# A change to a kernel

A Trainium2 kernel in Tile. Each change is traced through the code before it is run; then its result is given, and at the end why.

## The inputs

From the reference program:

~~~python
D_MODEL = 1024
BATCH = 1
SEQ = 256
DEPTH = 2
HEAD_DIM = 64
A_HEADS = 6
A_KV_HEADS = 2
B_HEADS = 6
C_HEADS = 4
C_KV_HEADS = 2
MIX_WIDTH = HEAD_DIM * (A_HEADS + B_HEADS + C_HEADS)
PROJ_WIDTHS = (A_HEADS * HEAD_DIM, A_KV_HEADS * HEAD_DIM, A_KV_HEADS * HEAD_DIM,
               B_HEADS * HEAD_DIM, B_HEADS * HEAD_DIM, B_HEADS * HEAD_DIM,
               C_HEADS * HEAD_DIM, C_KV_HEADS * HEAD_DIM, C_KV_HEADS * HEAD_DIM)
PROJ_WIDTH = sum(PROJ_WIDTHS)
ROPE_THETA = 10000.0
GRID_W = 64
Q_BLOCK = 128
DILATED_PATTERNS = ((128, 1), (512, 4), (2048, 16))
LOCAL_HALF_WINDOW = 128
LOCAL_BLOCK = 128
PEER_HEADS = 8
N_KEYS = 128
N_EXPERTS = N_KEYS * N_KEYS
PEER_TOPK = 16
PEER_DK = 128
PEER_CHUNK = 128
NORM_EPS = 1e-6
NEG_INF = -1e30
ATTN_SCALE = HEAD_DIM ** -0.5
kernel_name = "hybrid_parallel_heads_peer_encoder"
_drawn_inputs = setup_inputs
def setup_inputs(seed: int = 0) -> dict:
    key = jax.random.key(seed)
    ks = jax.random.split(key, 12)
    f32 = jnp.float32
    nrm = lambda k, shape: jax.random.normal(k, shape, dtype=f32)
    return {
        "x": nrm(ks[0], (BATCH, SEQ, D_MODEL)),
        "attn_norm": 1.0 + 0.02 * nrm(ks[1], (DEPTH, D_MODEL)),
        "w_in": nrm(ks[2], (DEPTH, D_MODEL, PROJ_WIDTH)) * D_MODEL ** -0.5,
        "qk_gain": 1.0 + 0.02 * nrm(ks[3], (DEPTH, 3, 2, HEAD_DIM)),
        "sink_logits": 0.5 * nrm(ks[4], (DEPTH, C_HEADS)),
        "out_norm": 1.0 + 0.02 * nrm(ks[5], (DEPTH, MIX_WIDTH)),
        "w_out": nrm(ks[6], (DEPTH, MIX_WIDTH, D_MODEL)) * MIX_WIDTH ** -0.5,
        "ffn_norm": 1.0 + 0.02 * nrm(ks[7], (DEPTH, D_MODEL)),
        "peer_wq": nrm(ks[8], (DEPTH, D_MODEL, PEER_HEADS * PEER_DK)) * D_MODEL ** -0.5,
        "peer_keys": nrm(ks[9], (DEPTH, PEER_HEADS, 2, N_KEYS, PEER_DK // 2)) * (PEER_DK // 2) ** -0.5,
        "peer_u": nrm(ks[10], (DEPTH, N_EXPERTS, D_MODEL)) * D_MODEL ** -0.5,
        "peer_v": nrm(ks[11], (DEPTH, N_EXPERTS, D_MODEL)) * PEER_HEADS ** -0.5,
    }
def setup_inputs(seed=0):
    import zlib
    import numpy as np
    out = dict(_drawn_inputs(seed))
    spreads = {}
    factors = {'sink_logits': 8.0}
    for name, (base, spread) in spreads.items():
        noise = np.random.default_rng([zlib.crc32(name.encode()), seed]).standard_normal(out[name].shape)
        drawn = base * np.exp(spread * noise) if base else spread * noise
        out[name] = __import__('jax').numpy.asarray(drawn.astype(out[name].dtype))
    for name, factor in factors.items():
        out[name] = (out[name] * factor).astype(out[name].dtype)
    return out
~~~

## The kernel

This version passes the check below. Parts that the changes do not touch are left out, as marked.

~~~python
import math
from contextlib import ExitStack
import concourse.bass as bass
import concourse.tile as tile
from concourse import mybir
from concourse._compat import with_exitstack
F32 = mybir.dt.float32
I32 = mybir.dt.int32
BF = mybir.dt.bfloat16
U32 = mybir.dt.uint32
AF = mybir.ActivationFunctionType
OP = mybir.AluOpType
# ... lines 13 to 18 stand in the diff
C_ID = 0
C_IO = 128
C_BB = 144
C_BC = 656
# ... lines 23 to 42 stand in the diff
    CI = cp.tile([128, C_BB], F32, name="CI")
    ident = CI[:, C_ID:C_ID + 128]
    iota = CI[:, C_IO:C_IO + 16]
    biasB = CON[:, 0:512].rearrange("p (b k) -> p b k", b=2)
    biasC = CON[:, 512:1024].rearrange("p (b k) -> p b k", b=2)
    tab = CON[:, 1024:1536].rearrange("p (b t d) -> p b t d", b=2, t=4)
# ... lines 49 to 56 stand in the diff
    FG = cp.tile([128, 1024], F32, name="FG")
    GA = cp.tile([128, 24], F32, name="GA")
    SK = cp.tile([128, 4], F32, name="SK")
# ... lines 60 to 88 stand in the diff
            nc.sync.dma_start(GA, gains[l])
        g = QG[l] = big(f"qkg{l}")
        nc.sync.dma_start(g[:, :768], qkg[l].partition_broadcast(128))
    def load_late(l):
        nc.sync.dma_start(KEYS, keys[l])
        nc.sync.dma_start(SK, sinks[l].partition_broadcast(128))
        nc.sync.dma_start(FG, ffn_gain[l].partition_broadcast(128))
    def rope_tables(l):
        gv = QG[l][:, :768].rearrange("p (w s d) -> p w s d", w=2, s=6)
        for b in range(2):
            for m in range(3):
                for w in range(2):
                    t = 2 * (m > 0) + w
                    nc.vector.tensor_tensor(
                        out=RT[:, b, w, 2 * m:2 * m + 2, :], in0=gv[:, w, 2 * m:2 * m + 2, :],
                        in1=tab[:, b, t:t + 1, :].to_broadcast([128, 2, 64]), op=OP.mult)
                    nc.vector.tensor_scalar(RT[:, b, w, 2 * m, :], RT[:, b, w, 2 * m, :],
                                            0.125, None, OP.mult)
    def rsqrt(a, n, name, tag="rs_r"):
        t = sp.tile([128, n], I32, tag="rs_i", name=f"{name}_i")
        w = sp.tile([128, n], F32, tag="rs_w", name=f"{name}_w")
        h = sp.tile([128, n], F32, tag="rs_h", name=f"{name}_h")
        r = sp.tile([128, n], F32, tag=tag, name=f"{name}_r")
        nc.vector.tensor_scalar(t, a.bitcast(I32), 1, None, OP.logical_shift_right)
        nc.vector.tensor_scalar(h, a, -0.5, None, OP.mult)
        nc.vector.tensor_scalar(t, t, -1.0, float(0x5F3759DF), OP.mult, OP.add)
        src = t.bitcast(F32)
        for _ in range(3):
# ... lines 117 to 122 left out
            src = r
        return r
    def rms_of(src, name, tag="rs_r"):
        sq = big(f"{name}_sq")
        ss = sp.tile([128, 2], F32, tag="ss", name=f"{name}_ss")
        for z in range(2):
            nc.scalar.activation(sq[:, z * 512:(z + 1) * 512], src[:, z * 512:(z + 1) * 512], AF.Square,
                                 scale=1.0 / 32, accum_out=ss[:, z:z + 1])
        nc.vector.tensor_scalar(ss[:, 0:1], ss[:, 0:1], ss[:, 1:2], EPS, OP.add, OP.add)
        return rsqrt(ss[:, 0:1], 1, name, tag)
    def transposes(src, n, dst_evac, name):
        for j0 in range(0, n, 4):
            m = min(4, n - j0)
            p = ps(f"{name}_{j0}")
            for j in range(m):
                nc.tensor.transpose(p[:, j * 128:(j + 1) * 128],
                                    src[:, (j0 + j) * 128:(j0 + j + 1) * 128], ident)
            dst_evac(j0, m, p[:, :m * 128].rearrange("p (j t) -> p j t", t=128))
    HT = {}
    RH = {}
    def norm_h(l, b):
        h = big(f"hT{l}{b}")
        HT[l, b] = h.rearrange("p (k t) -> p k t", k=8)
        def ev(j0, m, p):
            nc.vector.tensor_tensor(out=HT[l, b][:, j0:j0 + m, :], in0=p,
                                    in1=GA[:, j0:j0 + m].unsqueeze(2).to_broadcast([128, m, 128]),
                                    op=OP.mult)
        transposes(X[:, b, :], 8, ev, f"hTp{l}{b}")
        RH[l, b] = rms_of(X[:, b, :], f"h{l}{b}", f"rh{b}")
    def qk_rope(raw, h0, nh, groups, b, name):
        cs = slice(h0 * 64, (h0 + nh) * 64)
        rawv = raw[:, cs].rearrange("p (h d) -> p h d", d=64)
        t1 = big(f"{name}_t1")
        t2 = big(f"{name}_t2")
        a1 = t1[:, :nh * 64].rearrange("p (h d) -> p h d", d=64)
# ... lines 158 to 168 stand in the diff
            q = 2 if s < 2 else 1
            e = 32 // q
            for c in range(q):
                for z in range(2):
                    o = c * 32 + z * e
                    i = c * 32 + (1 - z) * e
# ... lines 175 to 211 stand in the diff
    def keys_t(l, b, j0, j1):
        p = ps(f"kT{l}{b}{j0}")[:, :(j1 - j0) * 128]
        for j in range(j0, j1):
            nc.tensor.transpose(p[:, (j - j0) * 128:(j - j0 + 1) * 128],
                                KRAW[l, b][:, j * 128:(j + 1) * 128], ident)
        nc.scalar.activation(KT[:, j0:j1, b * 128:(b + 1) * 128], p.rearrange("p (j t) -> p j t", t=128), AF.Copy)
    QRAW = {}
    def proj_q(l, b):
        raw = QRAW[l, b] = big(f"qraw{l}{b}")
# ... lines 221 to 237 stand in the diff
        transposes(raw, 8, ev, f"qT{l}{b}")
        yield
    def pair_info(p):
        if p < 3:
            return 0, [(p + 3 * s, s) for s in range(2)]
        if p < 6:
            return 1, [(2 * (p - 3) + s, 2 + 2 * (p - 3) + s) for s in range(2)]
        return 2, [(p - 6 + 2 * s, 8 + s) for s in range(2)]
    KTILE = [0, 0, 0, 1, 2, 3, 4, 4]
# ... lines 247 to 258 stand in the diff
        def scores(g):
            SC[g] = [ps(f"sc{l}{b}{g}{s}") for s in range(2)]
            for i in range(2):
                pr = 2 * g + i
                for s in range(2):
                    nc.tensor.matmul(SC[g][s][:, i * 256:(i + 1) * 256], QT[s * 64:(s + 1) * 64, pr, :],
                                     KT[s * 64:(s + 1) * 64, KTILE[pr], :], start=True, stop=True)
        def softmax(g):
            P = PR[g] = big(f"P{l}{b}{g}").rearrange("p (j k) -> p j k", j=4)
            m = sp.tile([128, 4], F32, tag="am", name=f"m{l}{b}{g}")
            nm = sp.tile([128, 4], F32, tag="anm", name=f"nm{l}{b}{g}")
            ls = sp.tile([128, 4], F32, tag="als", name=f"l{l}{b}{g}")
            src = {}
            for i in range(2):
                kind, _ = pair_info(2 * g + i)
                for s in range(2):
                    j = 2 * i + s
                    sv = SC[g][s][:, i * 256:(i + 1) * 256]
                    if kind == 0:
                        nc.vector.tensor_reduce(out=m[:, j:j + 1], in_=sv, axis=AX.X, op=OP.max)
                        src[j] = sv
                    else:
                        bias = (biasB if kind == 1 else biasC)[:, b, :]
                        nc.vector.tensor_tensor_reduce(out=P[:, j, :], in0=sv, in1=bias, scale=1.0,
                                                       scalar=NEG, op0=OP.add, op1=OP.max,
                                                       accum_out=m[:, j:j + 1])
# ... lines 285 to 288 left out
            for j in range(4):
                nc.scalar.activation(P[:, j, :], src[j], AF.Exp, bias=nm[:, j:j + 1], scale=1.0,
                                     accum_out=ls[:, j:j + 1])
# ... lines 292 to 297 left out
        def divide(g):
            P = PR[g]
# ... lines 300 to 305 left out
        def values(g):
            P = PR[g]
# ... lines 308 to 314 left out
        def pv(g):
# ... lines 316 to 321 left out
            for pair in zip(lo, hi):
                for t in range(2):
                    for o, mt, vh, j in pair:
                        nc.tensor.matmul(mix[mt // 4][o * 64:o * 64 + 64, mt % 4, :], V[:, t, vh * 64:(vh + 1) * 64],
                                         PTT[g][:, t, j, :], start=(t == 0), stop=(t == 1),
                                         skip_group_check=True)
        RM = {}
        def leave(g):
            m0, m1 = GROUPS[g]
            for a, e in ((m0, min(m1, 4)), (max(m0, 4), m1)):
                if a >= e:
                    continue
                src = mix[a // 4][:, a % 4:a % 4 + e - a, :]
                nc.vector.tensor_tensor(out=mT[:, a:e, :], in0=src,
                                        in1=GA[:, 8 + a:8 + e].unsqueeze(2).to_broadcast([128, e - a, 128]),
                                        op=OP.mult)
                nc.scalar.activation(sq[:, a:e, :], src, AF.Square)
        def project(g):
            m0, m1 = GROUPS[g]
            if idle and g == 0:
                pw = pa.tile([128, 1024], F32, tag="hm", name=f"wo{l}{b}{g}")
                pz = [pw[:, 0:512], pw[:, 512:1024]]
            else:
                pz = [ps(f"wo{l}{b}{g}{z}") for z in range(2)]
            def norm():
                t = ps(f"mss{l}{b}{g}")
                for m in range(m0, m1):
                    nc.tensor.matmul(t[:, 0:1], sq[:, m, :], ones, start=(m == m0), stop=(m == m1 - 1))
                ss = sp.tile([128, 1], F32, tag="mss", name=f"mssb{l}{b}{g}")
                nc.vector.tensor_scalar(ss, t[:, 0:1], 1.0 / (128 * (m1 - m0)), EPS, OP.mult, OP.add)
                return rsqrt(ss, 1, f"mr{l}{b}{g}")
            if g == 2:
# ... lines 354 to 360 stand in the diff
                yield
            for z in range(2):
                xs = X[:, b, z * 512:(z + 1) * 512]
                nc.vector.scalar_tensor_tensor(out=xs, in0=pz[z], scalar=r[:, 0:1], in1=xs,
# ... lines 365 to 376 stand in the diff
        if idle:
# ... lines 378 to 407 stand in the diff
        yield from project(2)
        h2t = big(f"h2T{l}{b}").rearrange("p (k t) -> p k t", k=8)
        H2T[l, b] = h2t
        def ev(j0, m, p):
            nc.vector.tensor_tensor(out=h2t[:, j0:j0 + m, :], in0=p,
                                    in1=GA[:, 16 + j0:16 + j0 + m].unsqueeze(2).to_broadcast([128, m, 128]),
                                    op=OP.mult)
        transposes(X[:, b, :], 8, ev, f"h2Tp{l}{b}")
        yield
        RF[l, b] = rms_of(X[:, b, :], f"f{l}{b}", f"rf{b}")
        yield
    def mixer_in(l, b):
        H2[l, b] = pa.tile([128, 1024], F32, tag="hm", name=f"h2p{l}{b}")
        for z in range(2):
# ... lines 422 to 431 stand in the diff
        yield
        for val, idx, src, scr in lists:
            nc.vector.match_replace(out=scr, in_to_replace=val[:, 0:8], in_values=src, imm_value=NEG)
        yield
        for val, idx, src, scr in lists:
            nc.vector.max(out=val[:, 8:16], in_=scr)
        yield
        for val, idx, src, scr in lists:
            nc.vector.max_index(out=idx[:, 0:8], in_max=val[:, 0:8], in_values=src)
        yield
        for val, idx, src, scr in lists:
            nc.vector.max_index(out=idx[:, 8:16], in_max=val[:, 8:16], in_values=scr)
        yield
    def route(l, b, h0, n):
        nm = f"{l}{b}{h0}"
        pq = ps(f"rq{nm}")
# ... lines 448 to 458 stand in the diff
            for p in range(2):
                nc.tensor.matmul(pk[p][:, hh * 128:(hh + 1) * 128], q2[p * 64:(p + 1) * 64, hh * 128:(hh + 1) * 128],
                                 KEYS[p * 64:(p + 1) * 64, h0 + hh, :], start=True, stop=True)
        for p in range(2):
            nc.scalar.activation(sS[:, p, :n * 128], pk[p][:, :n * 128], AF.Copy, scale=RF[l, b][:, 0:1])
        yield
        val = sp.tile([128, 2, 2, 16], F32, tag="rval", name=f"rv{nm}")[:, :, :n]
        idx = sp.tile([128, 2, 2, 16], U32, tag="ridx", name=f"ri{nm}")[:, :, :n]
        scr = sp.tile([128, 2, 128], F32, tag="rscr", name=f"rscr{nm}", bufs=1)
        pos = sp.tile([128, 2, 16], U32, tag="rpos", name=f"rpos{nm}")[:, :n]
        FX = {}
        for hh in range(n):
            yield from top16(*[(val[:, p, hh, :], idx[:, p, hh, :], sS[:, p, hh * 128:(hh + 1) * 128], scr[:, p, :])
                               for p in range(2)])
            FX[hh] = sp.tile([128, 2, 16, 16], BF, tag="fx", name=f"fx{nm}{hh}")
            for p in range(2):
                nc.scalar.activation(FX[hh][:, p], idx[:, p, hh, :].unsqueeze(2).to_broadcast([128, 16, 16]),
                                     AF.Copy, scale=128.0 if p == 0 else 1.0)
            c = sp.tile([128, 112], F32, tag="rc", name=f"rc{nm}{hh}")
            nc.vector.tensor_tensor(out=c[:, :64].rearrange("p (a b) -> p a b", a=4),
                                    in0=val[:, 0, hh, 0:4].unsqueeze(2).to_broadcast([128, 4, 16]),
                                    in1=val[:, 1, hh, :].unsqueeze(1).to_broadcast([128, 4, 16]), op=OP.add)
            nc.vector.tensor_tensor(out=c[:, 64:].rearrange("p (a b) -> p a b", a=12),
                                    in0=val[:, 0, hh, 4:16].unsqueeze(2).to_broadcast([128, 12, 4]),
# ... lines 483 to 490 left out
        nc.vector.tensor_scalar(ib, pos, 48.0, -48.0, OP.max, OP.add)
        nc.vector.tensor_scalar(ib, ib, 2, None, OP.logical_shift_right)
        yield
        nc.vector.tensor_tensor(out=aw, in0=ia, in1=ib, op=OP.max)
        nc.vector.tensor_copy(ab[:, 0], aw)
        t1 = sp.tile([128, 2, 16], F32, tag="rt1", name=f"rt1{nm}")[:, :n]
        nc.vector.tensor_scalar(t1, aw, 4.0, 48.0, OP.mult, OP.add)
        nc.vector.scalar_tensor_tensor(out=t1, in0=aw, scalar=16.0, in1=t1, op0=OP.mult, op1=OP.min)
        nc.vector.tensor_tensor(out=ab[:, 1], in0=pos, in1=t1, op=OP.subtract)
        yield
        cs = slice(16 * h0, 16 * (h0 + n))
        for hh in range(n):
            eq = sp.tile([128, 2, 16, 16], BF, tag="eq", name=f"eq{nm}{hh}", bufs=1)
            nc.vector.tensor_tensor(out=eq, in0=ab[:, :, hh, :].unsqueeze(2).to_broadcast([128, 2, 16, 16]),
                                    in1=iox.unsqueeze(1).to_broadcast([128, 2, 16, 16]), op=OP.is_equal)
            yield
            nc.vector.tensor_tensor(out=eq, in0=eq, in1=FX[hh], op=OP.mult)
            yield
            nc.vector.tensor_reduce(out=EF[l, b][:, 16 * (h0 + hh):16 * (h0 + hh) + 16],
                                    in_=eq.rearrange("p w x k -> p k (w x)"), axis=AX.X, op=OP.add)
            yield
        ei = sp.tile([128, 32], I32, tag="ei", name=f"ei{nm}", bufs=4)
        nc.vector.tensor_copy(ei[:, :16 * n], EF[l, b][:, cs])
        for hh in range(n):
# ... lines 515 to 569 stand in the diff
            for g in list(gens):
                if next(g, 0) == 0:
                    gens.remove(g)
    def chain(*gens):
        for g in gens:
            for _ in g:
                yield 1
    def once(f, *a):
        f(*a)
        yield 1
    def steps(gen, n):
        for _ in range(n):
            if next(gen, 0) == 0:
                return
    def rest(gen):
        for _ in gen:
            pass
    HEADS = ((0, 1), (1, 1), (2, 2), (4, 2), (6, 2))
# ... lines 588 to 683 stand in the diff
    con = np.zeros((128, C_END), np.float32)
    con[:, C_ID:C_ID + 128] = np.eye(128, dtype=np.float32)
    con[:, C_IO:C_IO + 16] = np.arange(16)
    k = np.arange(256)
    bB = np.zeros((128, 2, 256), np.float32)
    bC = np.zeros((128, 2, 256), np.float32)
    tab = np.zeros((128, 2, 4, 64), np.float32)
    e = np.arange(64)
    f64 = (10000.0 ** (-np.arange(0, 64, 2) / 64.0)).astype(np.float32)
    f32 = (10000.0 ** (-np.arange(0, 32, 2) / 32.0)).astype(np.float32)
    for b in range(2):
        q = (p + 128 * b)[:, None]
        d = np.abs(q - k[None, :])
        cnt = np.zeros((128, 256))
        for w, r in ((128, 1), (512, 4), (2048, 16)):
            half = w // (2 * r)
            cnt += (d % r == 0) & (d // r <= half)
        bB[:, b] = np.where(cnt > 0, np.log(np.maximum(cnt, 1)), -1e30)
        bC[:, b] = np.where(d <= 128, 0.0, -1e30)
        pos = (p + 128 * b).astype(np.float32)[:, None]
        row, col = np.floor(pos / 64), pos % 64
        angA = np.where(e[None, :] < 32, row, col).astype(np.float32) * f32[e % 16][None, :]
        ang1 = pos * f64[e % 32][None, :]
        sgA = np.where(e % 32 < 16, -1.0, 1.0)
        sg1 = np.where(e < 32, -1.0, 1.0)
        tab[:, b, 0] = np.cos(angA.astype(np.float64))
        tab[:, b, 1] = np.sin(angA.astype(np.float64)) * sgA
        tab[:, b, 2] = np.cos(ang1.astype(np.float64))
        tab[:, b, 3] = np.sin(ang1.astype(np.float64)) * sg1
    con[:, C_BB:C_BB + 512] = bB.reshape(128, 512)
    con[:, C_BC:C_BC + 512] = bC.reshape(128, 512)
    con[:, C_TAB:C_TAB + 512] = tab.reshape(128, 512)
    return con
def kernel(x, attn_norm, w_in, qk_gain, sink_logits, out_norm, w_out, ffn_norm, peer_wq, peer_keys,
           peer_u, peer_v):
    import numpy as np
    import concourse.bacc as _bacc
    from concourse.bass_utils import run_bass_kernel_spmd as _run
    A = [np.asarray(t) for t in (x, attn_norm, w_in, qk_gain, sink_logits, out_norm, w_out, ffn_norm,
                                 peer_wq, peer_keys, peer_u, peer_v)]
    x, attn_norm, w_in, qk_gain, sink_logits, out_norm, w_out, ffn_norm, peer_wq, peer_keys, peer_u, peer_v = A
    L = w_in.shape[0]
    b = np.cumsum([0, 384, 128, 128, 384, 384, 384, 256, 128, 128])
    qa, ka, va, qb, kb, vb, qc, kc, vc = [w_in[:, :, b[i]:b[i + 1]] for i in range(9)]
# ... lines 728 to 735 stand in the diff
                            ffn_norm.reshape(L, 8, 128).transpose(0, 2, 1)], axis=2)
    e = np.arange(64)
    swA, sw1 = e ^ 16, e ^ 32
    g = qk_gain.reshape(L, 6, 64)
# ... lines 740 to 750 stand in the diff
        feeds[f"in_{name}_dram"] = a
        args.append(nc.dram_tensor(f"in_{name}_dram", a.shape, mybir.dt.from_np(a.dtype), kind="ExternalInput").ap())
    args.append(nc.dram_tensor("out_0_dram", (256, 1024), F32, kind="ExternalOutput").ap())
    with tile.TileContext(nc) as tc:
        tile_trunk(tc, *args)
    r = _run(nc, [feeds], core_ids=[0])
    return r.results[0]["out_0_dram"].reshape(1, 256, 1024)
~~~

## The check

Each version is built for the chip and then run in the instruction-level simulator with its race detector on. The run must end, and the outputs must be finite and agree with the reference within bounds. A version can fail by a data race, a semaphore race, a deadlock, NaN or inf, wrong values, a read of memory that it has not written, or a refusal by the build. The simulator fills memory that was never written with NaN and refuses most reads of bytes that still belong to an earlier tile. Tile gives a tile its slot at its first write; tiles of one tag take their slots in the order in which the code first writes them, while other ready work may be reordered; a deadlock over slots is found when the kernel is built.

## Change 1, to the kernel above

~~~diff
--- before.py
+++ after.py
@@ -13,6 +13,8 @@
 AX = mybir.AxisListType
 PSUM = bass.MemoryType.PSUM
 NEG = -3.0e38
+N8 = 15
+N4 = 9
 EPS = 1e-6
 NKV = 1280
 NK = 640
@@ -23,20 +25,29 @@
 C_TAB = 1168
 C_END = 1680
 @with_exitstack
-def tile_trunk(ctx: ExitStack, tc: tile.TileContext, x, wkv, wq_in, w_out, wq, keys, u0, u1, v0, v1,
+def tile_trunk(ctx: ExitStack, tc: tile.TileContext, x, wkv, wq_in, w_out, wq, keys, uv0, uv1,
                cons, qkg, sinks, gains, ffn_gain, out):
     nc = tc.nc
     L = wkv.shape[0]
     ctx.enter_context(tc.manual_schedule())
     cp = ctx.enter_context(tc.tile_pool(name="cp", bufs=1))
-    wp = ctx.enter_context(tc.tile_pool(name="wp", bufs=8))
-    t4 = ctx.enter_context(tc.tile_pool(name="t4", bufs=18))
+    wp = ctx.enter_context(tc.tile_pool(name="wp", bufs=N8))
+    t4 = ctx.enter_context(tc.tile_pool(name="t4", bufs=N4))
     sp = ctx.enter_context(tc.tile_pool(name="sp", bufs=2))
-    pp = ctx.enter_context(tc.tile_pool(name="pp", bufs=4, space=PSUM))
+    pp = ctx.enter_context(tc.tile_pool(name="pp", bufs=2, space=PSUM))
     pa = ctx.enter_context(tc.tile_pool(name="pa", bufs=1, space=PSUM))
     def big(name):
         return t4.tile([128, 1024], F32, tag="t4", name=name)
+    def slab(name):
+        return wp.tile([128, 2048], F32, tag="w8", name=name)
+    def bank(tag, name):
+        return pa.tile([128, 512], F32, tag=tag, name=name)
+    WIDE = [True, 0]
     def ps(name):
+        if WIDE[0]:
+            WIDE[1] = (WIDE[1] + 1) % 4
+            if WIDE[1] >= 2:
+                return bank(f"mx{WIDE[1] - 2}", name)
         return pp.tile([128, 512], F32, tag="ps", name=name)
     X = cp.tile([128, 2, 1024], F32, name="X")
     CON = cp.tile([128, C_END - C_BB], F32, name="CON")
@@ -49,8 +60,6 @@
     iox = cp.tile([128, 16, 16], BF, name="iox")
     ones = cp.tile([128, 1], F32, name="ones")
     nc.vector.memset(ones, 1.0)
-    Z = cp.tile([128, 4, 4, 64], F32, name="Z")
-    nc.gpsimd.memset(Z, 0.0)
     KT = cp.tile([128, 5, 256], F32, name="KT")
     V = cp.tile([128, 2, NK], F32, name="V")
     KEYS = cp.tile([128, 8, 128], F32, name="KEYS")
@@ -60,29 +69,22 @@
     RT = cp.tile([128, 2, 2, 6, 64], F32, name="RT")
     QT = cp.tile([128, 8, 128], F32, name="QT")
     WKV, WQI, WO, WQ = {}, {}, {}, {}
-    def load_kv(l, ks=range(8)):
-        WKV.setdefault(l, [])
-        for k in ks:
-            t = wp.tile([128, NKV], F32, tag="wkv", name=f"wkv{l}_{k}")
-            nc.sync.dma_start(t, wkv[l, k * 128:(k + 1) * 128, :])
-            WKV[l].append(t)
-    def load_wq(l):
-        WQ[l] = []
-        for k in range(8):
-            t = big(f"wqr{l}_{k}")
-            nc.sync.dma_start(t, wq[l, k * 128:(k + 1) * 128, :])
-            WQ[l].append(t)
-    def keep_wq(l):
-        for k in range(8):
-            t = wp.tile([128, 1024], F32, tag="wq", name=f"wq{l}_{k}")
-            nc.scalar.activation(t, WQ[l][k], AF.Copy)
-            WQ[l][k] = t
-    def load_k(l, src, dst, tag, name):
-        dst[l] = []
-        for k in range(8):
-            t = wp.tile([128, NKV if tag == "wkv" else 1024], F32, tag=tag, name=f"{name}{l}_{k}")
-            nc.sync.dma_start(t[:, :1024], src[l, k * 128:(k + 1) * 128, :])
-            dst[l].append(t)
+    def load(src, dst, l, name, tiles):
+        for i in tiles:
+            t = slab(f"{name}{l}_{i}")
+            nc.sync.dma_start(t, src[l, i])
+            dst.setdefault(l, []).append(t)
+    def w_kv(l, k, c0, n):
+        if n == 256:
+            return WKV[l][2].rearrange("p (k c) -> p k c", k=8)[:, k, :]
+        i = (0 if c0 == 0 else 3) + k // 4
+        return WKV[l][i].rearrange("p (k c) -> p k c", k=4)[:, k % 4, :]
+    def w_qi(l, k, c):
+        return WQI[l][2 * c + k // 4].rearrange("p (k c) -> p k c", k=4)[:, k % 4, :]
+    def w_o(l, m, z):
+        return WO[l][m // 2].rearrange("p (m c) -> p m c", m=2)[:, m % 2, z * 512:(z + 1) * 512]
+    def w_q(l, k, h):
+        return WQ[l][h // 2].rearrange("p (k c) -> p k c", k=8)[:, k, (h % 2) * 128:(h % 2) * 128 + 128]
     QG = {}
     def load_small(l):
         if l:
@@ -158,11 +160,15 @@
         a2 = t2[:, :nh * 64].rearrange("p (h d) -> p h d", d=64)
         nc.scalar.activation(t1[:, :nh * 64], raw[:, cs], AF.Square, scale=0.125)
         ss = sp.tile([128, nh], F32, tag="qss", name=f"{name}_ss")
+        yield
         nc.vector.tensor_reduce(out=ss, in_=a1, axis=AX.X, op=OP.add)
         nc.vector.tensor_scalar(ss, ss, EPS, None, OP.add)
+        yield
         r = rsqrt(ss, nh, f"{name}_r")
+        yield
         nc.vector.tensor_tensor(out=rawv, in0=rawv, in1=r.unsqueeze(2).to_broadcast([128, nh, 64]),
                                 op=OP.mult)
+        yield
         for f, n, s in groups:
             nc.vector.tensor_tensor(out=a1[:, f:f + n, :], in0=rawv[:, f:f + n, :],
                                     in1=RT[:, b, 0, s:s + 1, :].to_broadcast([128, n, 64]), op=OP.mult)
@@ -175,37 +181,28 @@
                     nc.vector.tensor_tensor(out=a2[:, f:f + n, o:o + e], in0=rawv[:, f:f + n, i:i + e],
                                             in1=RT[:, b, 1, s:s + 1, o:o + e].to_broadcast([128, n, e]),
                                             op=OP.mult)
+            yield
         nc.vector.tensor_tensor(out=rawv, in0=a1, in1=a2, op=OP.add)
     KRAW = {}
     KCH = ((0, 512), (512, 256), (768, 512))
-    def proj_kv(l, b, early=False):
+    def proj_kv(l, b):
         raw = KRAW[l, b] = big(f"kraw{l}{b}")
-        r = RH[l, b][:, 0:1]
-        P = {}
-        if early:
-            for c0, n in KCH:
-                P[c0] = ps(f"pkv{l}{b}{c0}")
+        for c0, n in KCH:
+            p = ps(f"pkv{l}{b}{c0}")
             for k in range(8):
-                for c0, n in KCH:
-                    nc.tensor.matmul(P[c0][:, :n], HT[l, b][:, k, :], WKV[l][k][:, c0:c0 + n],
-                                     start=(k == 0), stop=(k == 7))
-                yield
-        for c0, n in KCH:
-            if not early:
-                P[c0] = ps(f"pkv{l}{b}{c0}")
-                for k in range(8):
-                    nc.tensor.matmul(P[c0][:, :n], HT[l, b][:, k, :], WKV[l][k][:, c0:c0 + n],
-                                     start=(k == 0), stop=(k == 7))
-                    if k % 2 == 1:
-                        yield
-            p = P[c0]
+                nc.tensor.matmul(p[:, :n], HT[l, b][:, k, :], w_kv(l, k, c0, n), start=(k == 0), stop=(k == 7))
+                if k % 2 == 1:
+                    yield
+            r = RH[l, b][:, 0:1]
             if c0 == 0:
                 nc.scalar.activation(raw[:, :512], p, AF.Copy, scale=r)
-                qk_rope(raw, 0, 8, ((0, 2, 1), (2, 6, 3)), b, f"kr{l}{b}")
+                yield
+                yield from qk_rope(raw, 0, 8, ((0, 2, 1), (2, 6, 3)), b, f"kr{l}{b}")
             elif c0 == 512:
                 nc.scalar.activation(raw[:, 512:640], p[:, :128], AF.Copy, scale=r)
                 nc.scalar.activation(V[:, b, :128], p[:, 128:256], AF.Copy, scale=r)
-                qk_rope(raw, 8, 2, ((0, 2, 5),), b, f"ks{l}{b}")
+                yield
+                yield from qk_rope(raw, 8, 2, ((0, 2, 5),), b, f"ks{l}{b}")
             else:
                 nc.scalar.activation(V[:, b, 128:], p, AF.Copy, scale=r)
             yield
@@ -221,17 +218,14 @@
         for c in range(2):
             p = ps(f"pq{l}{b}{c}")
             for k in range(8):
-                nc.tensor.matmul(p, HT[l, b][:, k, :], WQI[l][k][:, c * 512:(c + 1) * 512],
+                nc.tensor.matmul(p, HT[l, b][:, k, :], w_qi(l, k, c),
                                  start=(k == 0), stop=(k == 7))
                 if k == 7:
                     nc.scalar.activation(raw[:, c * 512:(c + 1) * 512], p, AF.Copy, scale=RH[l, b][:, 0:1])
                 yield
-    def warm(p, n):
-        for _ in range(n):
-            nc.tensor.matmul(p[:, :512], ident, CON[:, :512], start=True, stop=True)
     def rope_q(l, b):
         raw = QRAW[l, b]
-        qk_rope(raw, 0, 16, ((0, 6, 0), (6, 6, 2), (12, 4, 4)), b, f"qr{l}{b}")
+        yield from qk_rope(raw, 0, 16, ((0, 6, 0), (6, 6, 2), (12, 4, 4)), b, f"qr{l}{b}")
         yield
         def ev(j0, m, p):
             nc.scalar.activation(QT[:, j0:j0 + m, :], p, AF.Copy)
@@ -247,12 +241,10 @@
     H2, H2T = {}, {}
     GROUPS = ((0, 3), (3, 6), (6, 8))
     RF = {}
-    def attn(l, b, idle=False):
-        if idle:
-            mix = [pa.tile([128, 4, 128], F32, tag=f"acc{z}", name=f"mix{l}{b}{z}") for z in range(2)]
-        else:
-            mx = pa.tile([128, 8, 128], F32, tag="hm", name=f"mix{l}{b}")
-            mix = [mx[:, 0:4], mx[:, 4:8]]
+    def attn(l, b, filler=None):
+        idle = filler is not None
+        mix = [bank(f"acc{z}" if idle else f"mx{z}", f"mix{l}{b}{z}").rearrange("p (m q) -> p m q", m=4)
+               for z in range(2)]
         mT = big(f"mT{l}{b}").rearrange("p (m q) -> p m q", m=8)
         sq = big(f"msq{l}{b}").rearrange("p (m q) -> p m q", m=8)
         SC, PR, PTT, SM = {}, {}, {}, {}
@@ -354,7 +346,7 @@
                 r = norm()
             for z in range(2):
                 for m in range(m0, m1):
-                    nc.tensor.matmul(pz[z], mT[:, m, :], WO[l][m][:, z * 512:(z + 1) * 512],
+                    nc.tensor.matmul(pz[z], mT[:, m, :], w_o(l, m, z),
                                      start=(m == m0), stop=(m == m1 - 1))
                 if g < 2 and z == 0:
                     r = norm()
@@ -365,12 +357,15 @@
                                                op0=OP.mult, op1=OP.add)
         def wait(n):
             if idle:
-                warm(pa.tile([128, 1024], F32, tag="hm", name="warm"), n)
+                steps(filler, n)
         scores(0)
+        yield
         softmax(0)
         yield
         scores(1)
+        yield
         softmax(1)
+        yield
         divide(0)
         wait(4)
         yield
@@ -378,30 +373,35 @@
             keys_t(l, 1, 4, 5)
         values(0)
         scores(2)
+        yield
         divide(1)
         softmax(2)
         yield
         pv(0)
         values(1)
         scores(3)
+        yield
         divide(2)
         softmax(3)
         yield
         pv(1)
         wait(1)
         values(2)
+        yield
         leave(0)
         divide(3)
         yield
         yield from project(0)
         pv(2)
         values(3)
+        yield
         leave(1)
         yield
         p1 = project(1)
         next(p1)
         yield
         pv(3)
+        yield
         leave(2)
         yield
         yield from p1
@@ -422,10 +422,11 @@
             hs = slice(z * 512, (z + 1) * 512)
             nc.vector.scalar_tensor_tensor(out=H2[l, b][:, hs], in0=X[:, b, hs], scalar=RF[l, b][:, 0:1],
                                            in1=FG[:, hs], op0=OP.mult, op1=OP.mult)
-    BEST, EF, EI, DOT, DONE = {}, {}, {}, {}, {}
+    BEST, EF, EI, DOT, DONE, GATE, ACT = {}, {}, {}, {}, {}, {}, {}
     def route_alloc(l, b):
-        BEST[l, b] = sp.tile([128, 8, 16], F32, tag="best", name=f"best{l}{b}", bufs=1)
+        BEST[l, b] = sp.tile([128, 8, 16], F32, tag="best", name=f"best{l}{b}")
         EF[l, b] = sp.tile([128, 128], F32, tag="ef", name=f"ef{l}{b}", bufs=1)
+        GATE[l, b] = sp.tile([128, 8, 16], F32, tag="gate", name=f"gate{l}{b}")
     def top16(*lists):
         for val, idx, src, scr in lists:
             nc.vector.max(out=val[:, 0:8], in_=src)
@@ -448,11 +449,12 @@
         for hh in range(n):
             h = h0 + hh
             for k in range(8):
-                nc.tensor.matmul(pq[:, hh * 128:(hh + 1) * 128], WQ[l][k][:, h * 128:(h + 1) * 128],
+                nc.tensor.matmul(pq[:, hh * 128:(hh + 1) * 128], w_q(l, k, h),
                                  H2T[l, b][:, k, :], start=(k == 0), stop=(k == 7))
             yield
         q2 = sp.tile([128, 256], F32, tag="q2", name=f"q2{nm}", bufs=1)
         nc.scalar.activation(q2[:, :n * 128], pq[:, :n * 128], AF.Copy)
+        yield
         sS = sp.tile([128, 2, 256], F32, tag="sS", name=f"sS{nm}", bufs=1)
         pk = [ps(f"rs{nm}{p}") for p in range(2)]
         for hh in range(n):
@@ -515,55 +517,51 @@
             EI[l, b, h0 + hh] = ei[:, 16 * hh:16 * hh + 16]
         DONE.setdefault((l, b), set()).update(range(h0, h0 + n))
         yield
-    GATE, IDT = {}, {}
-    def gates(l, b):
-        g = sp.tile([128, 8, 16], F32, tag="gate", name=f"gate{l}{b}", bufs=1)
-        s = sp.tile([128, 8], F32, tag="gs", name=f"gs{l}{b}")
-        nc.vector.tensor_tensor(out=g, in0=BEST[l, b], in1=BEST[l, b][:, :, 0:1].to_broadcast([128, 8, 16]),
-                                op=OP.subtract)
+        g = GATE[l, b][:, h0:h0 + n, :]
+        best = BEST[l, b][:, h0:h0 + n, :]
+        s = sp.tile([128, 2], F32, tag="gs", name=f"gs{nm}")[:, :n]
+        nc.vector.tensor_tensor(out=g, in0=best, in1=best[:, :, 0:1].to_broadcast([128, n, 16]), op=OP.subtract)
         nc.scalar.activation(g, g, AF.Exp)
+        yield
         nc.vector.tensor_reduce(out=s, in_=g, axis=AX.X, op=OP.add)
         nc.vector.reciprocal(s, s)
-        nc.vector.tensor_tensor(out=g, in0=g, in1=s.unsqueeze(2).to_broadcast([128, 8, 16]), op=OP.mult)
-        GATE[l, b] = g
-        p = ps(f"idt{l}{b}")
-        nc.tensor.transpose(p[:, :128], EF[l, b], ident)
-        IDT[l, b] = sp.tile([128, 128], I32, tag="idt", name=f"idt{l}{b}")
-        nc.vector.tensor_copy(IDT[l, b], p[:, :128])
-    def u_slot(l, b, s):
-        t = t4.tile([128, 1024], F32, tag="t4", name=f"u{l}{b}{s}")
-        nc.gpsimd.indirect_dma_start(out=t, out_offset=None, in_=u_rows[l],
+        nc.vector.tensor_tensor(out=g, in0=g, in1=s.unsqueeze(2).to_broadcast([128, n, 16]), op=OP.mult)
+        GATED.setdefault((l, b), set()).update(range(h0, h0 + n))
+        yield
+    GATED = {}
+    ROW, ACC = {}, {}
+    def fetch(l, b, s):
+        t = ROW[l, b, s] = slab(f"uv{l}{b}{s}")
+        nc.gpsimd.indirect_dma_start(out=t, out_offset=None, in_=uv_rows[l],
                                      in_offset=bass.IndirectOffsetOnAxis(ap=EI[l, b, s // 16][:, s % 16:s % 16 + 1], axis=0))
-        nc.vector.scalar_tensor_tensor(out=t, in0=t, scalar=1.0, in1=H2[l, b], op0=OP.mult, op1=OP.mult,
-                                       accum_out=DOT[l, b][:, s:s + 1])
-    ACTT = {}
-    def acts(l, b):
-        a = sp.tile([128, 128], F32, tag="act", name=f"act{l}{b}", bufs=1)
-        nc.scalar.activation(a, DOT[l, b], AF.Gelu)
-        nc.vector.tensor_tensor(out=a, in0=a, in1=GATE[l, b].rearrange("p h k -> p (h k)"), op=OP.mult)
-        p = ps(f"actT{l}{b}")
-        nc.tensor.transpose(p[:, :128], a, ident)
-        ACTT[l, b] = sp.tile([128, 4, 32], F32, tag="actT", name=f"aT{l}{b}", bufs=1)
-        nc.vector.tensor_copy(ACTT[l, b], p[:, :128].rearrange("p (g t) -> p g t", g=4))
-    def z_cols(l, b, tt):
-        nc.scalar.activation(Z[:, tt % 4, :, 31:32], ACTT[l, b][:, :, tt:tt + 1], AF.Copy)
-    def v_group(l, b, tt, acc):
-        rows = []
-        for g in range(4):
-            t = t4.tile([128, 1024], F32, tag="t4", name=f"v{l}{b}{tt}_{g}")
-            c = g * 32 + tt
-            nc.gpsimd.indirect_dma_start(out=t, out_offset=None, in_=v_rows[l],
-                                         in_offset=bass.IndirectOffsetOnAxis(ap=IDT[l, b][:, c:c + 1], axis=0))
-            rows.append(t)
-        z = Z[:, tt % 4]
-        for h in range(2):
-            for g in range(4):
-                nc.tensor.matmul(acc[h][32 * g:32 * g + 32, :], z[:, g, 31 - tt:63 - tt],
-                                 rows[g][:, h * 512:(h + 1) * 512], start=(tt == 0), stop=(tt == 31),
-                                 skip_group_check=True, tile_position=(0, 32 * g))
-        if tt + 4 < 32:
-            z_cols(l, b, tt + 4)
-    u_rows, v_rows = (u0, u1), (v0, v1)
+        nc.vector.scalar_tensor_tensor(out=t[:, :1024], in0=t[:, :1024], scalar=1.0, in1=H2[l, b], op0=OP.mult,
+                                       op1=OP.mult, accum_out=DOT[l, b][:, s:s + 1])
+    DG = {}
+    def weigh(l, b, s):
+        a = ACT[l, b]
+        nc.scalar.activation(a[:, s:s + 2], DOT[l, b][:, s:s + 2], AF.Gelu)
+        gate = GATE[l, b].rearrange("p h k -> p (h k)")
+        for i in range(s, s + 2):
+            nc.scalar.activation(a[:, i:i + 1], a[:, i:i + 1], AF.Copy, scale=gate[:, i:i + 1])
+        for i in range(s, s + 2):
+            d = DG[l, b, i] = sp.tile([128, 128], F32, tag="dg", name=f"dg{l}{b}{i}", bufs=6)
+            nc.scalar.activation(d, ident, AF.Copy, scale=a[:, i:i + 1])
+    def gather_up(l, b, s):
+        for i in range(s, s + 2):
+            for h in range(2):
+                nc.tensor.matmul(ACC[l, b][h], DG[l, b, i], ROW[l, b, i][:, 1024 + h * 512:1536 + h * 512],
+                                 start=(i == 0), stop=(i == 127), skip_group_check=True)
+    def settle(l, b):
+        for z in range(2):
+            xs = X[:, b, z * 512:(z + 1) * 512]
+            nc.vector.tensor_tensor(out=xs, in0=xs, in1=ACC[l, b][z], op=OP.add)
+            if l == L - 1:
+                nc.sync.dma_start(out[b * 128:(b + 1) * 128, z * 512:(z + 1) * 512], xs)
+    def open_block(l, b):
+        DOT[l, b] = sp.tile([128, 128], F32, tag="dot", name=f"dot{l}{b}")
+        ACT[l, b] = sp.tile([128, 128], F32, tag="act", name=f"act{l}{b}")
+        mixer_in(l, b)
+    uv_rows = (uv0, uv1)
     def run(*gens):
         gens = list(gens)
         while gens:
@@ -588,96 +586,84 @@
     nc.sync.dma_start(X[:, 0, :], x[0:128, :])
     nc.sync.dma_start(CI, cons[:, :C_BB])
     nc.sync.dma_start(GA, gains[0])
-    load_kv(0, range(0, 2))
+    load(wkv, WKV, 0, "wkv", (0, 1))
     nc.sync.dma_start(X[:, 1, :], x[128:256, :])
-    load_kv(0, range(2, 4))
+    load(wkv, WKV, 0, "wkv", (2,))
     nc.sync.dma_start(CON[:, 1024:], cons[:, C_TAB:])
     load_small(0)
-    load_kv(0, range(4, 8))
-    load_k(0, wq_in, WQI, "wq", "wqi")
+    load(wkv, WKV, 0, "wkv", (3, 4))
+    load(wq_in, WQI, 0, "wqi", range(4))
     nc.sync.dma_start(CON[:, :1024], cons[:, C_BB:C_TAB])
     load_late(0)
     nc.vector.tensor_copy(iox, iota.unsqueeze(2).to_broadcast([128, 16, 16]))
     norm_h(0, 0)
-    kv = proj_kv(0, 0, True)
-    steps(kv, 3)
+    kv = proj_kv(0, 0)
+    steps(kv, 4)
     norm_h(0, 1)
-    steps(kv, 3)
     rope_tables(0)
-    rest(chain(kv, proj_q(0, 0)))
+    run(kv)
+    rest(proj_q(0, 0))
     rp = rope_q(0, 0)
-    steps(rp, 1)
     keys_t(0, 0, 0, 4)
     keys_t(0, 0, 4, 5)
     for l in range(L):
         if l:
             norm_h(l, 1)
-        rest(proj_kv(l, 1))
+        load(w_out, WO, l, "wo", range(4))
+        kv = proj_kv(l, 1)
         if l == 0:
-            rest(rp)
+            run(kv, rp)
+        else:
+            rest(kv)
+        load(wq, WQ, l, "wq", range(4))
         keys_t(l, 1, 0, 4)
-        load_k(l, w_out, WO, "wkv", "wo")
-        load_wq(l)
-        rest(attn(l, 0, True))
         pq1 = proj_q(l, 1)
+        rest(attn(l, 0, pq1))
+        route_alloc(l, 0)
+        rq = chain(*[route(l, 0, *h) for h in HEADS])
+        def routed(h, b):
+            while len(GATED.get((l, b), ())) < min(h + 1, 8):
+                steps(rq, 1)
+        while 0 not in DONE.get((l, 0), ()):
+            steps(rq, 1)
+            steps(pq1, 1)
+        rest(pq1)
+        WIDE[0] = False
+        open_block(l, 0)
+        bg = chain(rope_q(l, 1), attn(l, 1))
         for b in range(2):
-            DOT[l, b] = sp.tile([128, 128], F32, tag="dot", name=f"dot{l}{b}", bufs=1)
+            ACC[l, b] = [bank(f"acc{z}", f"acc{l}{b}{z}") for z in range(2)]
+            for s in range(128):
+                routed(min(s // 16 + 1, 7) if s % 16 else s // 16, b)
+                fetch(l, b, s)
+                if b == 1 and s == 1:
+                    settle(l, 0)
+                steps(rq, 2)
+                steps(bg, 1)
+                if s % 2:
+                    weigh(l, b, s - 1)
+                    if s > 1:
+                        gather_up(l, b, s - 3)
+                if b == 0 and s == 96:
+                    rest(bg)
+                    rest(rq)
+                    WIDE[0] = True
+                    route_alloc(l, 1)
+                    rq = chain(*[route(l, 1, *h) for h in HEADS])
+                if b == 1 and s == 16 and l + 1 < L:
+                    load_small(l + 1)
+                    load(wkv, WKV, l + 1, "wkv", range(5))
+                    rope_tables(l + 1)
+                    bg = chain(once(norm_h, l + 1, 0), proj_kv(l + 1, 0), once(keys_t, l + 1, 0, 0, 4),
+                               once(keys_t, l + 1, 0, 4, 5), once(load, wq_in, WQI, l + 1, "wqi", range(4)),
+                               once(load_late, l + 1), proj_q(l + 1, 0), rope_q(l + 1, 0))
+                if b == 1 and s == 64:
+                    rest(rq)
+            gather_up(l, b, 126)
             if b == 0:
-                route_alloc(l, 0)
-                rq = chain(*[route(l, 0, *h) for h in HEADS], once(gates, l, 0))
-            def ensure(h):
-                while len(DONE.get((l, b), ())) < min(h + 1, 8):
-                    steps(rq, 1)
-            if b == 1:
-                mixer_in(l, 1)
-            for h in range(8):
-                if h == 0 and b == 0:
-                    ensure(0)
-                    mixer_in(l, 0)
-                ensure(h + 1)
-                for k in range(16):
-                    u_slot(l, b, 16 * h + k)
-                    steps(rq, 1 + (k % 2))
-                    if b == 0 and h == 0:
-                        steps(pq1, 1)
-                if b == 0 and h == 0:
-                    rest(pq1)
-                    keep_wq(l)
-            rest(rq)
-            acts(l, b)
-            acc = [pa.tile([128, 512], F32, tag=f"acc{z}", name=f"acc{l}{b}{z}") for z in range(2)]
-            if b == 0:
-                route_alloc(l, 1)
-                bg = chain(rope_q(l, 1), attn(l, 1))
-                rq = chain(*[route(l, 1, 2 * hp, 2) for hp in range(4)], once(gates, l, 1))
-                per = 1
-            elif l + 1 < L:
-                load_small(l + 1)
-                load_late(l + 1)
-                load_kv(l + 1)
-                load_k(l + 1, wq_in, WQI, "wq", "wqi")
-                rope_tables(l + 1)
-                bg = chain(once(norm_h, l + 1, 0), proj_kv(l + 1, 0), once(keys_t, l + 1, 0, 0, 4),
-                           once(keys_t, l + 1, 0, 4, 5), proj_q(l + 1, 0), rope_q(l + 1, 0))
-                per = 2
-            else:
-                bg = iter(())
-                per = 1
-            for tt in range(4):
-                z_cols(l, b, tt)
-            for tt in range(32):
-                v_group(l, b, tt, acc)
-                steps(bg, per)
-                if b == 1 and tt in (29, 30):
-                    warm(ps("warm"), 2)
-                if b == 0 and tt >= 25:
-                    steps(rq, 7)
-            rest(bg)
-            for z in range(2):
-                xs = X[:, b, z * 512:(z + 1) * 512]
-                nc.vector.tensor_tensor(out=xs, in0=xs, in1=acc[z], op=OP.add)
-                if l == L - 1:
-                    nc.sync.dma_start(out[b * 128:(b + 1) * 128, z * 512:(z + 1) * 512], xs)
+                open_block(l, 1)
+        rest(bg)
+        settle(l, 1)
 def _constants():
     import numpy as np
     p = np.arange(128)
@@ -728,8 +714,14 @@
     def heads(t, order):
         s = t.reshape(L, 1024, -1, 64)[:, :, order]
         return s.reshape(L, 1024, -1)
+    def slabs(t, w, n):
+        t = t.reshape(L, 8 // n, n, 128, -1, w)
+        return t.transpose(0, 4, 1, 3, 2, 5).reshape(L, -1, 128, 2048)
     wkv = np.concatenate([ka, kb, kc, va, vb, vc], axis=2)
-    wqi = np.concatenate([heads(qa, [0, 3, 1, 4, 2, 5]), qb, heads(qc, [0, 2, 1, 3])], axis=2)
+    wkv = np.concatenate([slabs(wkv[:, :, :512], 512, 4), slabs(wkv[:, :, 512:768], 256, 8),
+                          slabs(wkv[:, :, 768:], 512, 4)], axis=1)
+    wqi = slabs(np.concatenate([heads(qa, [0, 3, 1, 4, 2, 5]), qb, heads(qc, [0, 2, 1, 3])], axis=2), 512, 4)
+    uv = [np.concatenate([peer_u[l], peer_v[l]], axis=1) for l in range(2)]
     keys = peer_keys.transpose(0, 2, 4, 1, 3).reshape(L, 128, 8, 128)
     gains = np.concatenate([attn_norm.reshape(L, 8, 128).transpose(0, 2, 1),
                             out_norm.reshape(L, 8, 128).transpose(0, 2, 1),
@@ -740,11 +732,11 @@
     gs = np.concatenate([g[:, 0:2][:, :, swA], g[:, 2:][:, :, sw1]], axis=1)
     qkg = np.concatenate([g, gs], axis=1).reshape(L, 768)
     arrays = {
-        "x": x.reshape(256, 1024), "wkv": wkv, "wqi": wqi, "w_out": w_out, "wq": peer_wq, "keys": keys,
-        "u0": peer_u[0], "u1": peer_u[1], "v0": peer_v[0], "v1": peer_v[1], "cons": _constants(), "qkg": qkg, "sinks": sink_logits[:, [0, 2, 1, 3]],
+        "x": x.reshape(256, 1024), "wkv": wkv, "wqi": wqi, "w_out": slabs(w_out, 1024, 2),
+        "wq": slabs(peer_wq, 256, 8), "keys": keys, "uv0": uv[0], "uv1": uv[1], "cons": _constants(), "qkg": qkg, "sinks": sink_logits[:, [0, 2, 1, 3]],
         "gains": gains, "ffn_gain": ffn_norm,
     }
-    nc = _bacc.Bacc("TRN2", target_bir_lowering=False, num_devices=1)
+    nc = _bacc.Bacc("TRN2", target_bir_lowering=False, num_devices=1, dynamic_dma_scratch_size=4096)
     feeds, args = {}, []
     for name, a in arrays.items():
         a = np.ascontiguousarray(a)
~~~

### Trace

1. Hunks in order.
- `N8 = 15`, `N4 = 9`; `uv0, uv1` replace u/v.
- Pools: `wp` 15 slots of tag `w8` [128, 2048] fp32; `t4` 18→9; `pp` 4→2; `ps` rotates into `pa` tags `mx0`, `mx1` while `WIDE[0]`.
- `Z` removed.
- `load`, `w_kv`, `w_qi`, `w_o`, `w_q`: slab views.
- `qk_rope` becomes a generator; `proj_kv` loses `early`; `warm` removed.
- `attn`: `mix` in `acc*` (filler) or `mx*`; `wait` steps the filler; more yields.
- `GATE` per head inside `route`; `fetch`, `weigh`, `gather_up`, `settle`, `open_block`; tags `dg`, `dot`, `act`, `gate`, `best`.
- New main schedule; host `slabs`; DMA scratch 4096.

2. PSUM: `pp` 2 + `hm` 2 + `acc0/1` 2 + `mx0/1` 2 = 8 banks. It fits exactly.

3. SBUF per partition, bytes. `wp` 122880, `t4` 36864. `cp`: X 8192, CON 6144, CI 576, iox 512, ones 32, KT 5120, V 5120, KEYS 4096, FG 4096, GA 96, SK 32, RT 6144, QT 4096 = 44256. Sum 204000. Printed `sp` tags: fx 2048, eq 1024, q2 1024, sS 2048, rscr 1024, rc 896, rval 512, ridx 512, rpos 256, rt1 256, ei 512, best 1024, ef 512, gate 1024, dot 1024, act 1024, dg 3072 = 17792; rsqrt tags 512, qss 128, small statistics about 800: roughly 19230. The tags of lines 483 to 490 are left out. About 2 KiB remains, so nothing printed overflows.

4. Layouts. `slabs(t, 512, 4)`: reshape (L, 2, 4, 128, c, 512), transposed to (L, c, khalf, p, n, w); slab index 2c + k//4, matching `w_qi`. `wkv`: slabs 0,1 for c0=0, slab 2 for n=256, slabs 3,4 for c0=768, matching `w_kv`. `w_out`: slab m//2, row block m%2. `wq`: slab h//2 with 256 columns, `(h % 2) * 128` selects the head. All four agree.

5. Arithmetic of `weigh`/`gather_up`. `d = ident * a[:, i]` is diagonal, so the matmul adds a[t]·V[t, :] to token t; columns 1024.. hold V. `start=(i == 0)` per separate bank. `gather_up` covers 0 (s=3), 2 (s=5), … 124 (s=127), then 126. `dg` live at s=3: 0..3, within 6. `routed` ensures head s//16 is gated before `weigh` reads it.

6. `t4` at the start, 9 slots. Live: qkg0, hT00, kraw00, hT01, plus t1, t2 → 6; `h_sq` is brief. During `run(kv, rp)`: hT01, kraw01, qraw00, four rope temporaries, qkg0 already released after `rope_tables` → 7. In `attn(l,0,pq1)`: hT01, qraw01, kraw01 until `keys_t(l, 1, 4, 5)`, mT, sq, P0, P1; the PTT allocation is left out. mT and sq take slots only at `leave(0)`, after kraw01 is freed. The count likely stays at 7 or fewer, within the 9.

7. `w8` at the start. wkv 5, wqi 4, wo 4 = 13. wq0, wq1 make 15; wq2, wq3 need wkv slots, freed by `proj_kv(l, 1)`, which is traced before `load(wq…)`. At the first `fetch`, wkv and wqi are done: wo 4, wq 4, 7 free for rows, which need at most 4 live (s=3). For b=1, s=16: wq 4 + wkv 5 + rows 4 = 13. The wqi load adds 4: does it precede release of wkv? It follows `proj_kv(l+1, 0)`, but wkv must stay until `proj_kv(l+1, 1)`. So wkv 5 + wqi 4 + rows 4 = 13, plus wq if routing of block 1 is unfinished = 17. Timing: `proj_kv` has 12 matmul yields, 2+1+1+1 others and ropes 6+5: 28; with norm_h and two keys, the load is near step 32, s≈48. Routing: an n=2 route has about 2+1+1+10+2 or more+6+3 = 27 or more yields, n=1 about 17; total about 115. `rq` gets 2 steps per s for s=97..127 (62), and 2 per s afterwards; the last route's wq matmuls likely start before s≈48. All wq slabs are free by then. Count 13, closed.

8. PSUM rotation: can `ps` hand out an `mx` bank that is still held? In `attn(l,0)`, WIDE is true and `mix` uses `acc*`; the four-way rotation pp, mx0, mx1, pp mimics the old four slots. The filler `proj_q(l,1)` holds `p` across yields. `wait(4)` issues k=0..3 of `pq{l}10`, leaving that accumulation open in one bank. Afterwards `keys_t(l,1,4,5)` takes one `ps`, `values(0)` (left out) takes at least one, `scores(2)` two, `values(1)`, `scores(3)` two more: well over four calls before `wait(1)`, which issues only k=4. The rest comes after `attn` ends.

9. Where does `pq` sit? If on `mx0` or `mx1` (one slot each), the fourth `ps` call after it asks for the same tag. That tile's first write needs `pq` released, which needs k=4..7, traced later on TensorE, and the evacuation after them. Under `manual_schedule` with TensorE matmuls in program order, this is a cycle. If on `pp`, one `pp` slot remains; `scores` draws two consecutive calls, and at counters 0,1 both are `pp`; those are sequentially resolvable, since SC[g][0] is released by softmax only after all four score matmuls: i=0,s=1 would wait for SC[g][0], whose i=1 matmul is later. That also cycles.

10. Count of `ps` calls, counter pre-incremented: norm_h00 2, pkv0 1, norm_h01 2, pkv 2, proj_q 2 (9), keys 2 (11), kv 3 and rope_q transposes 2 (16), keys_t 1 (17), scores(0) 18, 19, scores(1) 20, 21. `divide` is left out; if it draws none, `pq` is call 22, 22 mod 4 = 2 → `mx0`. Then keys 23 (mx1), `values(0)` transposes eight 128-blocks, two banks: 24, 25; `scores(2)` 26 → `mx0`, held by `pq`. With other unseen counts, call 26 still arrives before `wait(1)`. Were `divide(0)` to draw banks, `pq` moves to `mx1` (same cycle) or `pp` (cycle only if a score pair lands on counters 0,1).

11. Can reordering free it? The check allows other ready work to be reordered: k=4..7 of `pq` depend only on hT01 and wqi, both resident, and the evacuation writes qraw01, needing one `t4` slot. A scheduler that reorders would issue them and release `mx0`. Whether `tc.manual_schedule()` permits that is not settled here. Step 9's cycle is thus certain only if trace order is kept; the filler and yield placement of the code are built on trace order being issue order.

12. Remaining places. `ACC[l,1]` first write at s=3 follows `settle(l,0)` at s=1. `norm_h(l+1,0)` follows `load_small`; `load_late(l+1)` overwrites FG and KEYS after their readers in trace (step 7 timing: key matmuls of the last route near s≈15 or later, likely before the load). `hm` for H2[l,1] follows the last fetch of block 0. A fetch emits about 144 descriptor pairs of 16 B, small against 4096 B × 16 partitions.

13. Forecast. Layout and values are closed by steps 4 and 5. The first fault expected is the slot cycle on `mx0` between the open `pq` accumulation and `scores(2)`, found at build; an SBUF refusal is a lesser possibility, and a pass needs the scheduler to hoist the rest of `pq`.

Verdict before the run: it deadlocks (chance of passing: 33 in 100).

### Result

The version deadlocked.

~~~text
DeadlockException: Deadlock detected!
Tile sc0020_552 (needed by I-554, InstMatmult from kernel.py::256) is waiting for a slot of tag 'mx0' of pool 'pa' (bufs=1); all of that tag's slots are held by pq010_531.
If the tiles on a line above must be live at the same time, raise bufs= for their tag or give some of them another tag.
  line 746, in kernel: with tile.TileContext(nc) as tc:
~~~

## Trying a fix

Steps 8 to 10 found this fault: `pq010_531` is chunk 0 of `proj_q(0, 1)`, left open by `wait(4)`, and I-554 at line 256 is the `scores(2)` matmul asking for the only slot of `mx0`. The patch also closes printed holds of `pp` banks across yields in `route`, `scores` and `project`.

~~~diff
--- before.py
+++ after.py
@@ -351,22 +351,19 @@
                 if g < 2 and z == 0:
                     r = norm()
-                yield
-            for z in range(2):
                 xs = X[:, b, z * 512:(z + 1) * 512]
                 nc.vector.scalar_tensor_tensor(out=xs, in0=pz[z], scalar=r[:, 0:1], in1=xs,
                                                op0=OP.mult, op1=OP.add)
+                yield
         def wait(n):
             if idle:
                 steps(filler, n)
         scores(0)
-        yield
         softmax(0)
         yield
         scores(1)
-        yield
         softmax(1)
         yield
         divide(0)
-        wait(4)
+        wait(8)
         yield
         if idle:
@@ -374,5 +371,4 @@
         values(0)
         scores(2)
-        yield
         divide(1)
         softmax(2)
@@ -381,10 +377,9 @@
         values(1)
         scores(3)
-        yield
         divide(2)
         softmax(3)
         yield
         pv(1)
-        wait(1)
+        wait(8)
         values(2)
         yield
@@ -452,5 +447,4 @@
                 nc.tensor.matmul(pq[:, hh * 128:(hh + 1) * 128], w_q(l, k, h),
                                  H2T[l, b][:, k, :], start=(k == 0), stop=(k == 7))
-            yield
         q2 = sp.tile([128, 256], F32, tag="q2", name=f"q2{nm}", bufs=1)
         nc.scalar.activation(q2[:, :n * 128], pq[:, :n * 128], AF.Copy)
~~~

Eight filler steps trace one whole chunk and its evacuation, so no `pq` bank is open when `scores` draws. `route`, `scores` and `project` then release their `ps` banks before they yield, and two `pp` slots suffice. `qraw` takes its `t4` slot earlier; the likely live count is at most 7 of 9. Open `proj_kv` banks in block 1 meet at most about three route draws. SBUF space, the left-out lines and a later hidden fault remain the risks. Chance of passing: 66 in 100.

The patched version passed the check.

The patched version passed. That bears out that `pq010` held open was the fault, and cures it for the check; the patched version was not run on a chip. No run tested the hunks in `route`, `scores` and `project` alone, so they are not proven necessary. The patch gives up yields of the change and splits the filler into two whole chunks. `proj_kv(l + 1, 0)` still yields inside an accumulation beside `rq`.

## Why change 1 failed

While `WIDE[0]` is true, `ps` picks by counter, not by what is free, so it can ask for a bank whose holder has its last matmul and its evacuation written only later, as `pq010` had. The earlier kernel was protected twice: `wait` issued only closed `warm` matmuls, and `ps` drew from one four-slot tag.

On a chip. The build stops while the instructions are being ordered, so no program exists and nothing reaches a chip.

The trace in hindsight. Steps 8 to 10 decided it. The count of calls rested on left-out `divide` and `values`, guessed at zero and two `ps` calls; the message agrees with it.

One false sum, in step 7: "2+1+1+10+2 or more+6+3 = 27" adds to 25. It also rested on left-out lines of `route`, as did step 12's "s≈15". Step 6 lacked the `PTT` allocation, and it wrongly counted `qraw01` as live in `attn(l,0,pq1)`: in the failing version its first write is the evacuation after k=7, which comes after `attn` returns. Step 8 said that the rotation "mimics the old four slots", which is false: the old tag gave whichever slot was free. Step 9 called two score tiles on the one free `pp` slot "sequentially resolvable", which is false by its own reasoning: the i=0, s=1 matmul would wait for `SC[g][0]`, whose i=1 matmul is written later.

The result settles step 11: the rest of `pq` was not hoisted. Step 13's lesser fault, an SBUF refusal, is absent: the patched version keeps the same SBUF pools and builds.

To carry over. When a change deals PSUM tiles to one-slot tags by a counter and also steps a generator that yields in the middle of an accumulation, number the allocation calls. Check whether the open tile's tag comes round again before its last matmul and evacuation are written. Under `manual_schedule`, a matmul that asks for a slot of a tag with more slots fails in the same way once open tiles whose last matmuls are written later on TensorE hold them all.
